# A change to a kernel

A Trainium2 kernel in Tile for eight cores. Each change is traced through the code before it is run; then its result is given, and at the end why.

## The inputs

From the reference program:

~~~python
D_MODEL = 1024
BATCH = 1
SEQ = 512
DEPTH = 2
GRID_W = 64
CTX_LEN = 256
N_MIXERS = 2
N_POOL_GROUPS = 4
POOL_WINDOWS = (2, 4, 8, 16)
POOL_GROUP_DIM = D_MODEL // N_POOL_GROUPS
HEAD_DIM = 128
N_Q_HEADS = D_MODEL // HEAD_DIM
N_KV_HEADS = 2
Q_PER_KV = N_Q_HEADS // N_KV_HEADS
QKV_DIM = (N_Q_HEADS + 2 * N_KV_HEADS) * HEAD_DIM
ROPE_THETA = 10000.0
Q_BLOCK = 128
D_FF = 4 * D_MODEL
N_MOD = 6
EPS = 1e-6
N_POOL_LAYERS = (DEPTH + 1) // 2
N_ATTN_LAYERS = DEPTH // 2
kernel_name = 'hybrid_pool_attn_dit_block'
_drawn_inputs = setup_float32
def setup_float32(seed: int = 0) -> dict:
    key = jax.random.key(0)
    ks = jax.random.split(key, 20)
    f32 = jnp.float32
    nrm = lambda k, shape: jax.random.normal(k, shape, f32)
    gain = lambda k, shape: 1.0 + 0.05 * nrm(k, shape)
    return {
        'x': nrm(ks[0], (BATCH, SEQ, D_MODEL)),
        'c': nrm(ks[1], (BATCH, D_MODEL)),
        'ctx': nrm(ks[2], (BATCH, CTX_LEN, D_MODEL)),
        'c_ctx': nrm(ks[3], (D_MODEL,)),
        'w_ada': nrm(ks[4], (DEPTH, D_MODEL, N_MOD * D_MODEL)) * (0.5 * D_MODEL ** -0.5),
        'b_ada': 0.01 * nrm(ks[5], (DEPTH, N_MOD * D_MODEL)),
        'g_mix_pre': gain(ks[6], (DEPTH, D_MODEL)),
        'g_mix_post': gain(ks[7], (DEPTH, D_MODEL)),
        'g_mlp_pre': gain(ks[8], (DEPTH, D_MODEL)),
        'g_mlp_post': gain(ks[9], (DEPTH, D_MODEL)),
        'w_pool': nrm(ks[10], (N_POOL_LAYERS, N_POOL_GROUPS, POOL_GROUP_DIM, POOL_GROUP_DIM)) * POOL_GROUP_DIM ** -0.5,
        'pool_scale': 1.0 + 0.1 * nrm(ks[11], (N_POOL_LAYERS, D_MODEL)),
        'w_qkv': nrm(ks[12], (N_ATTN_LAYERS, D_MODEL, QKV_DIM)) * D_MODEL ** -0.5,
        'g_q': gain(ks[13], (N_ATTN_LAYERS, HEAD_DIM)),
        'g_k': gain(ks[14], (N_ATTN_LAYERS, HEAD_DIM)),
        'w_o': nrm(ks[15], (N_ATTN_LAYERS, D_MODEL, D_MODEL)) * D_MODEL ** -0.5,
        'w_mlp_in': nrm(ks[16], (DEPTH, D_MODEL, D_FF)) * D_MODEL ** -0.5,
        'w_mlp_out': nrm(ks[17], (DEPTH, D_FF, D_MODEL)) * D_FF ** -0.5,
    }
def setup_float32(seed=0):
    import zlib
    import numpy as np
    out = dict(_drawn_inputs(seed))
    spreads = {}
    factors = {'g_mix_pre': 3.306, 'g_mix_post': 2.891, 'g_mlp_post': 2.846, 'g_q': 8.0, 'g_k': 8.0}
    for name, (base, spread) in spreads.items():
        noise = np.random.default_rng([zlib.crc32(name.encode()), seed]).standard_normal(out[name].shape)
        drawn = base * np.exp(spread * noise) if base else spread * noise
        out[name] = __import__('jax').numpy.asarray(drawn.astype(out[name].dtype))
    for name, factor in factors.items():
        out[name] = (out[name] * factor).astype(out[name].dtype)
    return out
def setup_inputs():
    return {k: jnp.asarray(v).astype(jnp.bfloat16) for k, v in setup_float32(0).items()}
~~~

## The kernel

This version passes the check below. Parts that the changes do not touch are left out, as marked.

~~~python
import numpy as np
import concourse.bass as bass
from concourse import mybir
N = 8
SLOTS = 15
BULK = 3
GRID_W = 64
WINDOWS = (2, 4, 8, 16)
def input_shard_spec():
    return {"w_ada": (None, None, ("core_a", "core_b", "hbm"))}
def _window_starts(p):
    return min(max(64 * p - 8, 0), 432), min(max(32 * p - 8, 0), 208)
def _pool_tables():
    t = np.zeros((N, 128, 480), np.float32)
    for p in range(N):
        for (start, rows, base, L, own, n, col) in (
            (_window_starts(p)[0], 80, 0, 512, 64 * p, 64, 0),
            (_window_starts(p)[1], 48, 80, 256, 32 * p, 32, 64),
        ):
            for i in range(n):
                tok = own + i
                for g, w in enumerate(WINDOWS):
# ... lines 23 to 28 left out
def _rope_tables():
    t = np.zeros((N, 128, 128), np.float32)
    inv = (10000.0 ** (-np.arange(0, 64, 2, dtype=np.float64) / 64))
    for p in range(N):
        tok = 64 * p + np.arange(64)
        row, col = tok // GRID_W, tok % GRID_W
        for d in range(128):
            ang = (row if d < 64 else col) * inv[d % 32]
            t[p, d, :64] = np.cos(ang)
            t[p, d, 64:] = np.sin(ang)
    return t
def _rotation():
    t = np.zeros((128, 128), np.float16)
    for d in range(128):
        if d % 64 < 32:
            t[d + 32, d] = -1.0
        else:
            t[d - 32, d] = 1.0
    return t
class _Order:
    def __init__(self, idle):
        self.now, self.at, self.tasks, self.idle = 0.0, {}, [], idle
    def add(self, prio, gen, ready=0.0):
        self.tasks.append([prio, gen, ready])
    def later(self, delay, fn):
        def once():
            fn()
            return
            yield
        self.tasks.append([-1, once(), self.now + delay])
    def event(self, key, delay):
        self.at[key] = self.now + delay
    def run(self):
        while self.tasks:
            when = lambda t: t[2] if isinstance(t[2], float) else self.at.get(t[2], 1e9)
            ready = [t for t in self.tasks if when(t) <= self.now]
            if ready:
                t = min(ready, key=lambda t: t[0])
            else:
                t = min(self.tasks, key=lambda t: (when(t), t[0]))
                assert when(t) < 1e9, [t[2] for t in self.tasks]
                self.idle(when(t) - self.now)
                self.now = when(t)
            try:
                got = next(t[1])
                t[2] = got if isinstance(got, tuple) else self.now + float(got)
            except StopIteration:
                self.tasks.remove(t)
def kernel(tc, ins, outs):
    nc = tc.nc
    bf, f16, f32 = mybir.dt.bfloat16, mybir.dt.float16, mybir.dt.float32
    A, Op, X = mybir.ActivationFunctionType, mybir.AluOpType, mybir.AxisListType.X
    out = outs[0]
    SCALE = 128.0 ** -0.5
# ... lines 83 to 91 left out
    ):
        def ps(tag, shape, dt=f32):
            return psum.tile(shape, dt, name=tag, tag=tag, bufs={"big": 3, "mid": 2, "acc": 2, "sml": 1}[tag])
        def wk(tag, shape, dt, bufs):
            return work.tile(shape, dt, name=tag, tag=tag, bufs=bufs)
        def idle(gap):
            count = int((gap - 0.2) / 0.09)
            if count > 0:
                t = ps("sml", [128, 128])
                for _ in range(count):
                    nc.tensor.matmul(t[:], lhsT=ones[:], rhs=neg[:], start=True, stop=True)
        order = _Order(idle)
        def mm(o, lhsT, rhs, start, stop):
            cols = 1
            for d in rhs.shape[1:]:
                cols *= d
            order.now += max(0.026, cols * 0.000513)
            nc.tensor.matmul(o, lhsT=lhsT, rhs=rhs, start=start, stop=stop)
        nc.scalar.preload_act_table_set("natural_log_exp_and_others")
        pid_sp = nc.sync.partition_id()
# ... lines 112 to 115 left out
        cv = one.tile([16, 128], bf, name="cv")
        nc.sync.dma_start(out=cv[0:8, :], in_=ins["c"][0].rearrange("(a b) -> a b", b=128))
        nc.scalar.dma_start(out=cv[8:16, :], in_=ins["c_ctx"][:].rearrange("(a b) -> a b", b=128))
        idb = one.tile([128, 128], bf, name="idb")
# ... lines 120 to 122 left out
        def load(dst, src, limit=True):
            d = nc.sync.dma_start(out=dst, in_=src)
            if limit and len(bulk) >= BULK:
                tc.add_manual_dep(d.ins, bulk[-BULK].ins.name, mybir.DependencyInfo(mybir.DependencyClass.Sync, mybir.DependencyReason.DATA), reason="queue depth")
            bulk.append(d)
        def slot(shape):
            return wts.tile(shape, bf, name="slot", tag="slot", bufs=SLOTS)
        def rows(src, parts, width):
            per = 2048 // width
            ts = []
            for k in range(0, parts, per):
                t = slot([128, per, width])
                for h in range(0, per, per // 2):
                    load(t[:, h : h + per // 2], src(k + h, per // 2).rearrange("(k p) f -> p k f", p=128))
                ts.append(t)
            return lambda k: ts[k // per][:, k % per]
        def load_ada(i, limit):
            ts = []
            for k in (0, 2, 4, 6):
                t = wts.tile([128, 2, 768], bf, name="ada", tag="ada", bufs=4)
                load(t[:], ins["w_ada"][i, k * 128 : (k + 2) * 128, :].rearrange("(k p) f -> p k f", p=128), limit)
                ts.append(t)
            return ts
        ada0 = load_ada(0, False)
        xs = one.tile([128, 1024], bf, name="xs")
# ... lines 148 to 150 left out
        v1 = one.tile([96, 128], bf, name="v1")
        nc.scalar.dma_start(out=v1[:], in_=ins["b_ada"][:, :].rearrange("l (a b) -> (l a) b", b=128))
        ptab = one.tile([128, 5, 96], f16, name="ptab")
        nc.scalar.dma_start(out=ptab[:], in_=pool_tab[bass.ds(pid_act, 1), :, :].rearrange("o p (g t) -> (o p) g t", g=5))
        v2 = one.tile([74, 128], bf, name="v2")
# ... lines 156 to 160 left out
        rope = one.tile([128, 2, 64], f32, name="rope")
        nc.scalar.dma_start(out=rope[:], in_=rope_tab[bass.ds(pid_act, 1), :, :].rearrange("o p (a f) -> (o p) a f", a=2))
        rot = one.tile([128, 128], f16, name="rot")
# ... lines 164 to 168 left out
        def load_in(i):
            win[i] = rows(lambda k, m: ins["w_mlp_in"][i, k * 128 : (k + m) * 128, bass.ds(pid_sp * 512, 512)], 8, 512)
        def load_out(i):
            wout[i] = rows(lambda k, m: ins["w_mlp_out"][i, bass.ds(pid_sp * 512 + k * 128, m * 128), :], 4, 1024)
        load_in(0)
        ada1 = load_ada(1, True)
        held = len(bulk)
# ... lines 176 to 181 left out
        ones = one.tile([128, 128], bf, name="ones")
        nc.vector.memset(ones[:], 1.0)
        neg = one.tile([128, 128], bf, name="neg")
        nc.vector.memset(neg[:], -1.0)
        eps = one.tile([128, 1], f32, name="eps")
        nc.vector.memset(eps[:], 1e-6)
        U3, U2 = (0, 1, 2), (0, 1)
        CH = {0: ((0, 4), (4, 8)), 1: ((0, 8),), 2: ((0, 8),)}
        mods_all = [one.tile([128, 8, 12], f32, name=f"mods_all{i}") for i in range(2)]
        mods_own = [one.tile([128, 12], f32, name=f"mods_own{i}") for i in range(2)]
        h_all = [{u: [one.tile([128, 8, (b - a) * n], f16, name=f"h_all{i}{u}{a}") for a, b in CH[u]] for u in us} for i, us in ((0, U3), (1, U2))]
        p_all = [{u: [one.tile([128, 8, 2 * n], bf, name=f"p_all{i}{u}{j}") for j in range(4)] for u in us} for i, us in ((0, U3), (1, U2))]
        k_all = [one.tile([128, 2, 8, n], f16, name=f"k_all{u}") for u in U3]
        v_all = [one.tile([128, 2, 8, n], bf, name=f"v_all{u}") for u in U3]
        o_all = [one.tile([128, 8, 256], bf, name=f"o_all{u}") for u in U2]
# ... lines 197 to 200 left out
        with tc.collective(replica_groups=[list(range(N))], shared_outs=[t[:] for t in shared], sems=48) as cc:
            sems = iter(cc.sems)
            def gather(dst, src, pattern="R p f -> S p R f"):
                s = next(sems)
                return s, cc.remote_dma_broadcast_einops(dst, src, remote_sem=s, repeat=pattern), dst
            def alltoall(dst, src):
                s = next(sems)
                return s, cc.remote_dma_broadcast_einops(dst, src, remote_sem=s, rearrange="R p S f -> S p R f"), dst
            def arrive(t):
                cc.wait_inc(t[0], t[1], acquire=[t[2]])
            def ada_mods(i, w):
                mp = ps("sml", [128, 6, 2, 2])
                for k in range(8):
                    for j in range(6):
                        mm(mp[:, j], w[k // 2][:, k % 2, j * 128 : (j + 1) * 128], sil[:, k], k == 0 and j == 0, k == 7 and j == 5)
                nc.vector.tensor_reduce(mods_own[i][:], mp[:].rearrange("p j c h -> p (j c) h"), axis=X, op=Op.add)
                return gather(mods_all[i][:], mods_own[i][:])
            with tc.manual_schedule(engines={mybir.EngineType.PE, mybir.EngineType.DVE}):
                cT_ps = ps("mid", [128, 16], bf)
                nc.tensor.transpose(cT_ps[:], cv[:], idb[0:16, 0:16])
                cT = one.tile([128, 16], f32, name="cT")
                nc.vector.tensor_copy(cT[:], cT_ps[:])
                sg = one.tile([128, 16], f32, name="sg")
# ... lines 224 to 227 left out
                sil = one.tile([128, 8, 2, 2], bf, name="sil")
# ... lines 229 to 231 left out
                b_ps = ps("mid", [128, 96], bf)
                nc.tensor.transpose(b_ps[:], v1[:], idb[0:96, 0:96])
                bT = one.tile([128, 2, 48], f32, name="bT")
# ... lines 235 to 238 left out
                g_ps = ps("mid", [128, 74], bf)
                nc.tensor.transpose(g_ps[:], v2[:], idb[0:74, 0:74])
                gT = one.tile([128, 74], f32, name="gT")
                nc.vector.tensor_copy(gT[:], g_ps[:])
                junk = one.tile([128, 1024], bf, name="junk")
                ss = one.tile([128, 1], f32, name="ss")
                sp = one.tile([128, 2], f32, name="sp")
# ... lines 246 to 249 left out
                nc.scalar.activation(ss[:], ss[:], A.Exp, scale=-0.5)
                nc.vector.tensor_scalar(out=ptab[:, 0:4, :], in0=ptab[:, 0:4, :], scalar1=ss[:], scalar2=None, op0=Op.mult)
                idle(2.1)
                pd = []
                for u in U3:
                    t = ps("big", [128, 8, 2, n])
# ... lines 256 to 259 left out
                psq = one.tile([128, 8, 128], bf, name="psq")
                ps2 = one.tile([128, 8], f32, name="ps2")
# ... lines 262 to 264 left out
            def gv(j, i):
                return gT[:, 16 * j + 8 * i : 16 * j + 8 * i + 8].unsqueeze(2).to_broadcast([128, 8, 2])
            def mod_vectors(i):
                arrive(mx_[i])
                mall = mods_all[i][:].rearrange("p r (j c) -> p (r j) c", c=2)
                v = {nm: one.tile([128, 8, 2], f32, name=f"{nm}_{i}") for nm in ("a1", "g1", "a2", "g2")}
                def plus(o, j, k=1):
                    nc.vector.tensor_tensor(o, mall[:, 8 * j : 8 * (j + k)], bT[:, i, 8 * j : 8 * (j + k)].unsqueeze(2).to_broadcast([128, 8 * k, 2]), op=Op.add)
                def times(nm, j):
                    nc.vector.tensor_tensor(v[nm][:], v[nm][:], gv(j, i), op=Op.mult)
                mv[i] = v
                plus(v["a1"][:], 1)
                times("a1", 0)
                yield
                plus(v["g1"][:], 2)
                times("g1", 1)
                if i == 0:
                    nc.vector.tensor_tensor(v["g1"][:], v["g1"][:], gT[:, 64:72].unsqueeze(2).to_broadcast([128, 8, 2]), op=Op.mult)
                plus(v["a2"][:], 4)
                times("a2", 2)
                v["s2"] = one.tile([128, 8, 2], f16, name=f"s2_{i}")
                plus(v["s2"][:], 3)
                plus(v["g2"][:], 5)
                times("g2", 3)
                if i == 1:
                    v["s1"] = one.tile([128, 8, 2], f32, name="s1_1")
                    plus(v["s1"][:], 0)
                    v["S1"] = one.tile([128, 2, 8, n], f16, name="S1")
                    for c in range(2):
                        nc.vector.tensor_copy(v["S1"][:, c], v["s1"][:, :, c].unsqueeze(2).to_broadcast([128, 8, n]))
            def col(v, u):
                return v[:, :, u // 2].unsqueeze(2).to_broadcast([128, 8, n])
            def stats(sq, lhsT=None):
                t = ps("sml", [128, n])
                for c in range(8):
                    mm(t[:], ones[:] if lhsT is None else lhsT[:, c], sq[:, c, :], c == 0, c == 7)
                r = wk("r", [128, n], f32, 3)
                nc.scalar.activation(r[:], t[:], A.Ln, scale=1.0 / 1024, bias=eps[:])
                nc.scalar.activation(r[:], r[:], A.Exp, scale=-0.5)
                return r[:].unsqueeze(1).to_broadcast([128, 8, n])
            def norm(src, g, u, lhsT=None):
                sq = wk("sq", [128, 8, n], bf, 3)
                nc.scalar.activation(sq[:], src, A.Square)
                z = wk("z", [128, 8, n], f32, 4)
                nc.vector.tensor_tensor(z[:], src, col(g, u), op=Op.mult)
                yield 0.65
                r = stats(sq, lhsT)
                return z, r
            def post_norm(u, y, g, xin, xout, lhsT=None):
                z, r = yield from norm(y, g, u, lhsT)
                nc.vector.tensor_tensor(z[:], z[:], r, op=Op.mult)
                nc.vector.tensor_tensor(xout, z[:], xin, op=Op.add)
            x1 = [one.tile([128, 8, n], f32, name=f"x1{u}") for u in U3]
            x2 = [one.tile([128, 8, n], f32, name=f"x2{u}") for u in U3]
            x3 = [one.tile([128, 8, n], f32, name=f"x3{u}") for u in U2]
            hx, px, kx, vx = {}, {}, {}, {}
            def mlp_input(i, u, x):
                z, r = yield from norm(x, mv[i]["a2"], u)
                if i == 0:
                    order.event(("stats", u), 0.0)
                hx[i, u] = []
                for (a, b), dst in zip(CH[u], h_all[i][u]):
                    h = wk(f"h{b - a}", [128, (b - a) * n], f16, 3)
                    nc.vector.tensor_tensor(h[:].rearrange("p (c t) -> p c t", t=n), z[:, a:b], r[:, a:b], op=Op.mult)
                    def send(dst=dst, h=h, b=b):
                        hx[i, u].append(gather(dst[:], h[:]))
                        if b == CH[u][0][1]:
                            order.event(("h", i, u), (2.0 if i == 0 else 1.4) + (0.0 if u == 0 else 0.9))
                        if (i, u, b) == (0, 0, 4):
                            hold.append(cc.last_trigger)
                    order.later(1.0 + 0.025 * b, send)
            hold = []
            def start(u):
                dT = wk("dT", [128, 8, n], f16, 3)
                nc.vector.tensor_tensor(dT[:], pd[u][:, :, 0], col(mv[0]["a1"], u), op=Op.mult)
                yield 0.45
                y = ps("mid" if u else "acc", [128, 8, n])
                for c in range(8):
                    g, e = c // 2, c % 2
                    for k in range(2):
                        mm(y[:, c], wpool[:, g, k, e * 128 : (e + 1) * 128], dT[:, 2 * g + k], k == 0, k == 1)
                yield from post_norm(u, y[:], mv[0]["g1"], pd[u][:, :, 1], x1[u][:], psq)
                yield 1.7
                yield from mlp_input(0, u, x1[u][:])
            bias = [one.tile([128, 4, 2], f32, name=f"bias{i}") for i in range(2)]
            def shift_bias(i):
                t = ps("sml", [128, 4, 2])
                for f in range(4):
                    for k in range(8):
                        mm(t[:, f], win[i](k)[:, f * 128 : (f + 1) * 128], mv[i]["s2"][:, k], k == 0, k == 7)
                nc.vector.tensor_copy(bias[i][:], t[:])
                yield 0.0
            def mlp(i, u):
                yield ("h", i, u)
                banks = [ps("big", [128, k, 8 * n]) for k in (2, 1, 1)]
                up = [banks[0][:, 0], banks[0][:, 1], banks[1][:, 0], banks[2][:, 0]]
                act = wk("act", [128, 4, 8 * n], bf, 2)
                def evac(f):
                    r = wk("relu", [128, 8 * n], f16, 3)
                    nc.scalar.activation(r[:], up[f], A.Relu, bias=bias[i][:, f, u // 2 : u // 2 + 1])
                    nc.vector.tensor_tensor(act[:, f], r[:], r[:], op=Op.mult)
                pieces = list(zip(CH[u], h_all[i][u], hx[i, u]))
                for j, ((a, b), t, x) in enumerate(pieces):
                    arrive(x)
                    hv = t[:].rearrange("p r (c t) -> p r c t", t=n)
                    for f in range(4):
                        for k in range(a, b):
                            mm(up[f].rearrange("p (r t) -> p r t", t=n), win[i](k)[:, f * 128 : (f + 1) * 128], hv[:, :, k - a, :],
                               k == 0 and f != 1, k == 7 and f != 0)
                        if b == 8 and f > 0:
                            for e in (0, 1) if f == 1 else (f,):
                                evac(e)
                        yield 0.0
                px[i, u] = []
                order.event(("up", i, u), 0.0)
                yield 0.0
                for j in range(4):
                    po = wk("po", [128, 8, 2, n], bf, 5)
                    dn = ps("mid", [128, 2, 8 * n])
                    for f in range(4):
                        for c in range(2):
                            mm(dn[:, c], wout[i](f)[:, (2 * j + c) * 128 : (2 * j + c + 1) * 128], act[:, f], f == 0 and c == 0, f == 3 and c == 1)
                    pov, dnv = po[:].rearrange("p r c t -> p c r t"), dn[:].rearrange("p c (r t) -> p c r t", t=n)
                    if j % 2 == 0:
                        nc.scalar.copy(pov, dnv)
                    else:
                        nc.vector.tensor_copy(pov, dnv)
                    def send(j=j, po=po):
                        px[i, u].append(alltoall(p_all[i][u][j][:], po[:].rearrange("p r c t -> p r (c t)")))
                        order.event(("p", i, u, j), 1.9 if i == 0 else 1.3)
                        if j == 3:
                            order.event(("sent", i, u), 0.0)
                    order.later(0.85, send)
                    yield 0.0
            def sum_parts(i, u):
                yield ("p", i, u, 0)
                m = ps("acc", [128, 8, n])
                for j in range(4):
                    yield ("p", i, u, j)
                    arrive(px[i, u][j])
                    for r in range(8):
                        mm(m[:, 2 * j : 2 * j + 2].rearrange("p c t -> p (c t)"), idb[:], p_all[i][u][j][:, r, :], r == 0, r == 7)
                return m
            gcos = one.tile([128, 2, 64], f32, name="gcos")
            rq = one.tile([128, 2, 128], f16, name="rq")
            def head_consts():
                for j in range(2):
                    nc.vector.tensor_scalar(out=rq[:, j], in0=rot[:], scalar1=gT[:, 72 + j : 73 + j], scalar2=None, op0=Op.mult)
                    nc.vector.tensor_scalar(out=gcos[:, j], in0=rope[:, 0], scalar1=gT[:, 72 + j : 73 + j], scalar2=None, op0=Op.mult)
                yield 0.0
            def head_norm(src, heads):
                w = heads * n
                sq = wk("sq", [128, 256], bf, 3)[:, 0:w]
                nc.scalar.activation(sq, src, A.Square)
                yield 0.45 if heads == 2 else 0.65
                t = ps("mid", [128, w])
                mm(t[:], ones[:], sq, True, True)
                r = wk("hr", [128, 256], f32, 2)[:, 0:w]
                nc.scalar.activation(r, t[:], A.Ln, scale=1.0 / 128, bias=eps[:])
                nc.scalar.activation(r, r, A.Exp, scale=-0.5)
                qn = wk("qn", [128, 256], f16, 2)[:, 0:w]
                nc.vector.tensor_tensor(qn, src, r, op=Op.mult)
                return qn
            def rotate(qn, heads, j, u, out_t):
                w = heads * n
                rp = ps("mid", [128, w])
                mm(rp[:], rq[:, j], qn, True, True)
                sl = slice(n * u, n * u + n)
                t1 = wk("t1", [128, 256], f32, 2)[:, 0:w].rearrange("p (h t) -> p h t", t=n)
                nc.vector.tensor_tensor(t1, qn.rearrange("p (h t) -> p h t", t=n), gcos[:, j, sl].unsqueeze(1).to_broadcast([128, heads, n]), op=Op.mult)
                t2 = wk("t2", [128, 256], f32, 2)[:, 0:w].rearrange("p (h t) -> p h t", t=n)
                nc.vector.tensor_tensor(t2, rp[:].rearrange("p (h t) -> p h t", t=n), rope[:, 1, sl].unsqueeze(1).to_broadcast([128, heads, n]), op=Op.mult)
                nc.vector.tensor_tensor(out_t, t1, t2, op=Op.add)
            h1 = [one.tile([128, 8, n], f16, name=f"h1{u}") for u in U3]
            qT = [one.tile([128, 8, n], f16, name=f"qT{u}") for u in U2]
            vt = [one.tile([128, 2, 2, 128], bf, name=f"vt{u}") for u in U3]
            def middle(u):
                m = yield from sum_parts(0, u)
                yield from post_norm(u, m[:], mv[0]["g2"], x1[u][:], x2[u][:])
                yield 1.7
                yield ("mv", 1)
                z, r = yield from norm(x2[u][:], mv[1]["a1"], u)
                hz = wk("hz", [128, 8, n], f16, 2)
                nc.vector.tensor_tensor(hz[:], z[:], r, op=Op.mult)
                nc.vector.tensor_tensor(h1[u][:], hz[:], mv[1]["S1"][:, u // 2], op=Op.add)
                order.event(("h1", u), 1.7)
            def keys_values(u):
                yield ("h1", u)
                kv = ps("big", [128, 4, n])
                for j in (2, 3, 0, 1):
                    for k in range(8):
                        mm(kv[:, j], wkv(k)[:, j * 128 : (j + 1) * 128], h1[u][:, k], k == 0, k == 7)
                vo = wk("vo", [128, 2, n], bf, 2)
                nc.scalar.copy(vo[:], kv[:, 2:4])
                def send_v():
                    vx[u] = gather(v_all[u][:], vo[:], "R p h t -> S p h R t")
                    order.event(("v", u), 2.2)
                order.later(0.5, send_v)
                order.event(("kv", u), 0.1)
                kn = yield from head_norm(kv[:, 0:2].rearrange("p h t -> p (h t)"), 2)
                ko = wk("ko", [128, 2, n], f16, 2)
                if u < 2:
                    yield 1.1
                    rotate(kn, 2, 1, u, ko[:])
                else:
                    nc.vector.tensor_scalar(out=ko[:].rearrange("p h t -> p (h t)"), in0=kn, scalar1=gT[:, 73:74], scalar2=None, op0=Op.mult)
                yield 0.7 if u < 2 else 1.2
                kx[u] = gather(k_all[u][:], ko[:], "R p h t -> S p h R t")
                order.event(("k", u), 2.1)
            def queries(u):
                yield ("h1", u)
                q = ps("big", [128, 8, n])
                for j in range(8):
                    for k in range(8):
                        mm(q[:, j], wq(k)[:, j * 128 : (j + 1) * 128], h1[u][:, k], k == 0, k == 7)
                    if j % 2:
                        yield 0.0
                qn = yield from head_norm(q[:].rearrange("p h t -> p (h t)"), 8)
                yield 1.6
                rotate(qn, 8, 0, u, qT[u][:])
                order.event(("q", u), 1.3)
            def values(u):
                yield ("v", u)
                arrive(vx[u])
                t = ps("mid", [128, 2, 2, 128], bf)
                for hk in range(2):
                    for j in range(2):
                        nc.tensor.transpose(t[:, hk, j], v_all[u][:, hk, 4 * j : 4 * j + 4].rearrange("p r t -> p (r t)"), idb[:])
                nc.vector.tensor_copy(vt[u][:], t[:])
            mxs = one.tile([128, 2, 2, 2], f32, name="mxs")
            mq = one.tile([128, 4], f32, name="mq")
            dg = one.tile([128, 4, 128], bf, name="dg")
            def qtile(u, hk):
                return qT[u][:, 4 * hk : 4 * hk + 4].rearrange("p h t -> p (h t)")
            def keys(ku, hk):
                return k_all[ku][:, hk].rearrange("p r t -> p (r t)")
            def maxima():
                yield ("kv", 2)
                yield ("k", 0)
                arrive(kx[0])
                yield ("k", 1)
                arrive(kx[1])
                for u in U2:
                    yield ("q", u)
                    for hk in range(2):
                        s = ps("big", [128, 2, 256])
                        for ku in range(2):
                            mm(s[:, ku], qtile(u, hk), keys(ku, hk), True, True)
                        nc.vector.reduce_max(mxs[:, u, hk, 0:1], s[:].rearrange("p a b -> p (a b)"), axis=X)
                        yield 0.0
                yield ("k", 2)
                arrive(kx[2])
                with tc.manual_schedule(engines={mybir.EngineType.DVE}):
                    for u in U2:
                        s = ps("big", [128, 2, 256])
                        for hk in range(2):
                            mm(s[:, hk], qtile(u, hk), keys(2, hk), True, True)
                        for hk in range(2):
                            t = 2 * u + hk
                            nc.vector.reduce_max(mxs[:, u, hk, 1:2], s[:, hk], axis=X)
                            nc.vector.tensor_tensor(mq[:, t : t + 1], mxs[:, u, hk, 0:1], mxs[:, u, hk, 1:2], op=Op.max)
                            nc.vector.tensor_scalar(out=dg[:, t], in0=idb[:], scalar1=mq[:, t : t + 1], scalar2=None, op0=Op.mult)
                            order.event(("m", u, hk), 0.9 + 0.65 * t)
            def attend(u):
                yield ("m", u, 0)
                pT = wk("pT", [128, 2, 6, 128], f16, 2)
                for hk in range(2):
                    yield ("m", u, hk)
                    s = ps("big", [128, 4, 128])
                    for c in range(4):
                        mm(s[:, c], k_all[c // 2][:, hk, 4 * (c % 2) : 4 * (c % 2) + 4].rearrange("p r t -> p (r t)"), qtile(u, hk), True, False)
                        mm(s[:, c], neg[:], dg[:, 2 * u + hk], False, True)
                    nc.scalar.activation(pT[:, hk, 0:4], s[:], A.Exp, scale=SCALE)
                s = ps("big", [128, 2, 2, 128])
                for hk in range(2):
                    for c in range(2):
                        mm(s[:, hk, c], k_all[2][:, hk, 4 * c : 4 * c + 4].rearrange("p r t -> p (r t)"), qtile(u, hk), True, False)
                        mm(s[:, hk, c], neg[:], dg[:, 2 * u + hk], False, True)
                nc.scalar.activation(pT[:, :, 4:6], s[:], A.Exp, scale=SCALE)
                yield 0.9
                o = ps("mid", [128, 2, 2, 128])
                for hk in range(2):
                    for a in range(2):
                        for c in range(6):
                            mm(o[:, a, hk], ones[:] if a else vt[c // 2][:, hk, c % 2], pT[:, hk, c], c == 0, c == 5)
                rs = wk("rs", [128, 256], f32, 2)
                nc.scalar.activation(rs[:], o[:, 1].rearrange("p h q -> p (h q)"), A.Ln)
                nc.scalar.activation(rs[:], rs[:], A.Exp, scale=-1.0)
                oT = wk("oT", [128, 8, n], bf, 2)
                nc.vector.tensor_tensor(oT[:].rearrange("p h t -> p (h t)"), o[:, 0].rearrange("p h q -> p (h q)"), rs[:], op=Op.mult)
                yield 1.3
                y = ps("acc", [128, 8, n])
                for c in range(8):
                    for h in range(8):
                        mm(y[:, c], wo(h)[:, c * 128 : (c + 1) * 128], oT[:, h], h == 0, h == 7)
                    if c % 2:
                        yield 0.0
                yield from post_norm(u, y[:], mv[1]["g1"], x2[u][:], x3[u][:])
                yield 1.7
                yield from mlp_input(1, u, x3[u][:])
            def final(u):
                m = yield from sum_parts(1, u)
                x4 = wk("x4", [128, 8, n], bf, 2)
                yield from post_norm(u, m[:], mv[1]["g2"], x3[u][:], x4[:])
                yield 1.7
                if u == 0:
                    yield ("sent", 1, 1)
                f = ps("acc", [128, 256], bf)
                for c in range(8):
                    nc.tensor.transpose(f[32 * (c // 2) : 32 * (c // 2) + 32, (c % 2) * 128 : (c % 2) * 128 + 128], x4[:, c], idb[:])
                oo = wk("oo", [128, 256], bf, 2)
                nc.vector.tensor_copy(oo[:], f[:])
                yield 0.5
                arrive(gather(o_all[u][:], oo[:]))
                for q in range(4):
                    eng = nc.sync if q % 2 == 0 else nc.scalar
                    eng.dma_start(
                        out=out[0, :, q * 256 : q * 256 + 256].rearrange("(r w t) f -> w t r f", w=2, t=n)[u],
                        in_=o_all[u][32 * q : 32 * q + 32])
            def vectors(i):
                if i == 1:
                    yield ("up", 0, 0)
                    mx_[1] = ada_mods(1, ada1)
                    yield 6.0
                yield from ((0.0 for _ in mod_vectors(i)))
                order.event(("mv", 1), 0.0)
            first = mod_vectors(0)
            next(first)
            order.now = 11.9
            def rest():
                for _ in first:
                    pass
                yield 0.9
                yield from head_consts()
                yield ("stats", 0)
                yield from shift_bias(0)
            order.add(0, start(0), 11.5)
            order.add(1, start(1), 11.51)
            order.add(3, rest(), 11.505)
            order.add(2, start(2), 11.52)
            order.add(3.5, vectors(1), 11.5)
            for u in U3:
                order.add(30 + u, mlp(0, u), 11.5)
                order.add(6 - u, middle(u), 11.5)
                order.add(4 if u == 2 else 40.1 + u / 8, keys_values(u), 11.5)
                order.add(44 + u, values(u), 11.5)
            for u in U2:
                order.add(42 + u, queries(u), 11.5)
                order.add(8 + u, attend(u), 11.5)
                order.add(40 + u, mlp(1, u), 11.5)
                order.add(46 + u if u == 0 else 39, final(u), 11.5)
            order.add(7, maxima(), 11.5)
            def late_bias():
                yield ("kv", 2)
                yield from shift_bias(1)
            order.add(45.5, late_bias(), 11.5)
            with tc.manual_schedule(engines={mybir.EngineType.PE}):
                order.run()
~~~

## The check

Each version is built for the chip and then run in the instruction-level simulator with its race detector on. The run must end, and the outputs must be finite and agree with the reference within bounds. A version can fail by a data race, a semaphore race, a deadlock, NaN or inf, wrong values, a read of memory that it has not written, or a refusal by the build. The simulator fills memory that was never written with NaN and refuses most reads of bytes that still belong to an earlier tile. Tile gives a tile its slot at its first write; tiles of one tag take their slots in the order in which the code first writes them, while other ready work may be reordered; a deadlock over slots is found when the kernel is built.

## Change 1, to the kernel above

~~~diff
--- before.py
+++ after.py
@@ -46,8 +46,14 @@
             t[d - 32, d] = 1.0
     return t
 class _Order:
+    TICK, PHASE = 3.413, 1.51
     def __init__(self, idle):
-        self.now, self.at, self.tasks, self.idle = 0.0, {}, [], idle
+        self.now, self.at, self.tasks, self.idle, self.cols = 0.0, {}, [], idle, {}
+    def matmul(self, cols):
+        t = int((self.now - self.PHASE) / self.TICK)
+        warm = [self.cols.get(t - k, 0) >= 3060 for k in (1, 2)]
+        self.cols[t] = self.cols.get(t, 0) + cols
+        return max(0.0265, cols * ((0.000513 if warm[1] else 0.000417) if warm[0] else 0.000833))
     def add(self, prio, gen, ready=0.0):
         self.tasks.append([prio, gen, ready])
     def later(self, delay, fn):
@@ -94,18 +100,25 @@
             return psum.tile(shape, dt, name=tag, tag=tag, bufs={"big": 3, "mid": 2, "acc": 2, "sml": 1}[tag])
         def wk(tag, shape, dt, bufs):
             return work.tile(shape, dt, name=tag, tag=tag, bufs=bufs)
+        spare = [None]
         def idle(gap):
-            count = int((gap - 0.2) / 0.09)
-            if count > 0:
-                t = ps("sml", [128, 128])
-                for _ in range(count):
-                    nc.tensor.matmul(t[:], lhsT=ones[:], rhs=neg[:], start=True, stop=True)
+            end = order.now + gap - 0.15
+            if gap < 0.3:
+                return
+            if spare[0] is None:
+                spare[0] = ps("sml", [128, 160])
+            while order.now < end:
+                order.now += order.matmul(128)
+                nc.tensor.matmul(spare[0][:, 32:160], lhsT=ones[:], rhs=neg[:], start=True, stop=True)
+        def stat_tile():
+            t, spare[0] = spare[0], None
+            return ps("sml", [128, 160]) if t is None else t
         order = _Order(idle)
         def mm(o, lhsT, rhs, start, stop):
             cols = 1
             for d in rhs.shape[1:]:
                 cols *= d
-            order.now += max(0.026, cols * 0.000513)
+            order.now += order.matmul(cols)
             nc.tensor.matmul(o, lhsT=lhsT, rhs=rhs, start=start, stop=stop)
         nc.scalar.preload_act_table_set("natural_log_exp_and_others")
         pid_sp = nc.sync.partition_id()
@@ -249,7 +262,8 @@
                 nc.scalar.activation(ss[:], ss[:], A.Ln, scale=1.0 / 1024, bias=eps[:])
                 nc.scalar.activation(ss[:], ss[:], A.Exp, scale=-0.5)
                 nc.vector.tensor_scalar(out=ptab[:, 0:4, :], in0=ptab[:, 0:4, :], scalar1=ss[:], scalar2=None, op0=Op.mult)
-                idle(2.1)
+                order.now = 8.9
+                idle(2.35)
                 pd = []
                 for u in U3:
                     t = ps("big", [128, 8, 2, n])
@@ -295,11 +309,11 @@
             def col(v, u):
                 return v[:, :, u // 2].unsqueeze(2).to_broadcast([128, 8, n])
             def stats(sq, lhsT=None):
-                t = ps("sml", [128, n])
+                t = stat_tile()[:, 0:n]
                 for c in range(8):
-                    mm(t[:], ones[:] if lhsT is None else lhsT[:, c], sq[:, c, :], c == 0, c == 7)
+                    mm(t, ones[:] if lhsT is None else lhsT[:, c], sq[:, c, :], c == 0, c == 7)
                 r = wk("r", [128, n], f32, 3)
-                nc.scalar.activation(r[:], t[:], A.Ln, scale=1.0 / 1024, bias=eps[:])
+                nc.scalar.activation(r[:], t, A.Ln, scale=1.0 / 1024, bias=eps[:])
                 nc.scalar.activation(r[:], r[:], A.Exp, scale=-0.5)
                 return r[:].unsqueeze(1).to_broadcast([128, 8, n])
             def norm(src, g, u, lhsT=None):
@@ -307,7 +321,7 @@
                 nc.scalar.activation(sq[:], src, A.Square)
                 z = wk("z", [128, 8, n], f32, 4)
                 nc.vector.tensor_tensor(z[:], src, col(g, u), op=Op.mult)
-                yield 0.65
+                yield 0.6
                 r = stats(sq, lhsT)
                 return z, r
             def post_norm(u, y, g, xin, xout, lhsT=None):
@@ -329,22 +343,22 @@
                     def send(dst=dst, h=h, b=b):
                         hx[i, u].append(gather(dst[:], h[:]))
                         if b == CH[u][0][1]:
-                            order.event(("h", i, u), (2.0 if i == 0 else 1.4) + (0.0 if u == 0 else 0.9))
+                            order.event(("h", i, u), (1.9 if i == 0 else 1.5) + (0.0 if u == 0 else 0.9))
                         if (i, u, b) == (0, 0, 4):
                             hold.append(cc.last_trigger)
-                    order.later(1.0 + 0.025 * b, send)
+                    order.later(1.0 + 0.05 * (b - 4), send)
             hold = []
             def start(u):
                 dT = wk("dT", [128, 8, n], f16, 3)
                 nc.vector.tensor_tensor(dT[:], pd[u][:, :, 0], col(mv[0]["a1"], u), op=Op.mult)
-                yield 0.45
+                yield 0.6
                 y = ps("mid" if u else "acc", [128, 8, n])
                 for c in range(8):
                     g, e = c // 2, c % 2
                     for k in range(2):
                         mm(y[:, c], wpool[:, g, k, e * 128 : (e + 1) * 128], dT[:, 2 * g + k], k == 0, k == 1)
                 yield from post_norm(u, y[:], mv[0]["g1"], pd[u][:, :, 1], x1[u][:], psq)
-                yield 1.7
+                yield 1.55
                 yield from mlp_input(0, u, x1[u][:])
             bias = [one.tile([128, 4, 2], f32, name=f"bias{i}") for i in range(2)]
             def shift_bias(i):
@@ -416,7 +430,7 @@
                 w = heads * n
                 sq = wk("sq", [128, 256], bf, 3)[:, 0:w]
                 nc.scalar.activation(sq, src, A.Square)
-                yield 0.45 if heads == 2 else 0.65
+                yield 0.45 if heads == 2 else 0.6
                 t = ps("mid", [128, w])
                 mm(t[:], ones[:], sq, True, True)
                 r = wk("hr", [128, 256], f32, 2)[:, 0:w]
@@ -441,13 +455,13 @@
             def middle(u):
                 m = yield from sum_parts(0, u)
                 yield from post_norm(u, m[:], mv[0]["g2"], x1[u][:], x2[u][:])
-                yield 1.7
+                yield 1.55
                 yield ("mv", 1)
                 z, r = yield from norm(x2[u][:], mv[1]["a1"], u)
                 hz = wk("hz", [128, 8, n], f16, 2)
                 nc.vector.tensor_tensor(hz[:], z[:], r, op=Op.mult)
                 nc.vector.tensor_tensor(h1[u][:], hz[:], mv[1]["S1"][:, u // 2], op=Op.add)
-                order.event(("h1", u), 1.7)
+                order.event(("h1", u), 1.6)
             def keys_values(u):
                 yield ("h1", u)
                 kv = ps("big", [128, 4, n])
@@ -458,8 +472,8 @@
                 nc.scalar.copy(vo[:], kv[:, 2:4])
                 def send_v():
                     vx[u] = gather(v_all[u][:], vo[:], "R p h t -> S p h R t")
-                    order.event(("v", u), 2.2)
-                order.later(0.5, send_v)
+                    order.event(("v", u), 1.6)
+                order.later(0.4, send_v)
                 order.event(("kv", u), 0.1)
                 kn = yield from head_norm(kv[:, 0:2].rearrange("p h t -> p (h t)"), 2)
                 ko = wk("ko", [128, 2, n], f16, 2)
@@ -468,11 +482,14 @@
                     rotate(kn, 2, 1, u, ko[:])
                 else:
                     nc.vector.tensor_scalar(out=ko[:].rearrange("p h t -> p (h t)"), in0=kn, scalar1=gT[:, 73:74], scalar2=None, op0=Op.mult)
-                yield 0.7 if u < 2 else 1.2
+                yield 0.6 if u < 2 else 1.2
+                order.event(("ko", u), 0.0)
                 kx[u] = gather(k_all[u][:], ko[:], "R p h t -> S p h R t")
-                order.event(("k", u), 2.1)
+                order.event(("k", u), 1.25 if u == 2 else 1.8)
             def queries(u):
                 yield ("h1", u)
+                if u == 1:
+                    yield ("ko", 2)
                 q = ps("big", [128, 8, n])
                 for j in range(8):
                     for k in range(8):
@@ -482,15 +499,16 @@
                 qn = yield from head_norm(q[:].rearrange("p h t -> p (h t)"), 8)
                 yield 1.6
                 rotate(qn, 8, 0, u, qT[u][:])
-                order.event(("q", u), 1.3)
+                order.event(("q", u), 1.15)
             def values(u):
+                yield ("ko", 2)
                 yield ("v", u)
                 arrive(vx[u])
                 t = ps("mid", [128, 2, 2, 128], bf)
                 for hk in range(2):
                     for j in range(2):
                         nc.tensor.transpose(t[:, hk, j], v_all[u][:, hk, 4 * j : 4 * j + 4].rearrange("p r t -> p (r t)"), idb[:])
-                nc.vector.tensor_copy(vt[u][:], t[:])
+                nc.scalar.copy(vt[u][:], t[:])
             mxs = one.tile([128, 2, 2, 2], f32, name="mxs")
             mq = one.tile([128, 4], f32, name="mq")
             dg = one.tile([128, 4, 128], bf, name="dg")
@@ -498,33 +516,32 @@
                 return qT[u][:, 4 * hk : 4 * hk + 4].rearrange("p h t -> p (h t)")
             def keys(ku, hk):
                 return k_all[ku][:, hk].rearrange("p r t -> p (r t)")
-            def maxima():
-                yield ("kv", 2)
-                yield ("k", 0)
-                arrive(kx[0])
-                yield ("k", 1)
-                arrive(kx[1])
-                for u in U2:
-                    yield ("q", u)
+            def maxima(u):
+                yield ("ko", 2)
+                for ku in range(2):
+                    yield ("k", ku)
+                    if u == 0:
+                        arrive(kx[ku])
+                yield ("q", u)
+                for hk in range(2):
+                    s = ps("big", [128, 2, 256])
+                    for ku in range(2):
+                        mm(s[:, ku], qtile(u, hk), keys(ku, hk), True, True)
+                    nc.vector.reduce_max(mxs[:, u, hk, 0:1], s[:].rearrange("p a b -> p (a b)"), axis=X)
+                    yield 0.0
+                yield ("k", 2)
+                if u == 0:
+                    arrive(kx[2])
+                with tc.manual_schedule(engines={mybir.EngineType.DVE}):
+                    s = ps("big", [128, 2, 256])
                     for hk in range(2):
-                        s = ps("big", [128, 2, 256])
-                        for ku in range(2):
-                            mm(s[:, ku], qtile(u, hk), keys(ku, hk), True, True)
-                        nc.vector.reduce_max(mxs[:, u, hk, 0:1], s[:].rearrange("p a b -> p (a b)"), axis=X)
-                        yield 0.0
-                yield ("k", 2)
-                arrive(kx[2])
-                with tc.manual_schedule(engines={mybir.EngineType.DVE}):
-                    for u in U2:
-                        s = ps("big", [128, 2, 256])
-                        for hk in range(2):
-                            mm(s[:, hk], qtile(u, hk), keys(2, hk), True, True)
-                        for hk in range(2):
-                            t = 2 * u + hk
-                            nc.vector.reduce_max(mxs[:, u, hk, 1:2], s[:, hk], axis=X)
-                            nc.vector.tensor_tensor(mq[:, t : t + 1], mxs[:, u, hk, 0:1], mxs[:, u, hk, 1:2], op=Op.max)
-                            nc.vector.tensor_scalar(out=dg[:, t], in0=idb[:], scalar1=mq[:, t : t + 1], scalar2=None, op0=Op.mult)
-                            order.event(("m", u, hk), 0.9 + 0.65 * t)
+                        mm(s[:, hk], qtile(u, hk), keys(2, hk), True, True)
+                    for hk in range(2):
+                        t = 2 * u + hk
+                        nc.vector.reduce_max(mxs[:, u, hk, 1:2], s[:, hk], axis=X)
+                        nc.vector.tensor_tensor(mq[:, t : t + 1], mxs[:, u, hk, 0:1], mxs[:, u, hk, 1:2], op=Op.max)
+                        nc.vector.tensor_scalar(out=dg[:, t], in0=idb[:], scalar1=mq[:, t : t + 1], scalar2=None, op0=Op.mult)
+                        order.event(("m", u, hk), 1.15 + 0.82 * hk)
             def attend(u):
                 yield ("m", u, 0)
                 pT = wk("pT", [128, 2, 6, 128], f16, 2)
@@ -541,18 +558,20 @@
                         mm(s[:, hk, c], k_all[2][:, hk, 4 * c : 4 * c + 4].rearrange("p r t -> p (r t)"), qtile(u, hk), True, False)
                         mm(s[:, hk, c], neg[:], dg[:, 2 * u + hk], False, True)
                 nc.scalar.activation(pT[:, :, 4:6], s[:], A.Exp, scale=SCALE)
+                yield 0.85
+                o, l = ps("mid", [128, 2, 128]), ps("mid", [128, 2, 128])
+                for hk in range(2):
+                    for c in range(6):
+                        mm(l[:, hk], ones[:], pT[:, hk, c], c == 0, c == 5)
+                rs = wk("rs", [128, 256], f32, 2)
+                nc.scalar.activation(rs[:], l[:].rearrange("p h q -> p (h q)"), A.Ln)
+                nc.scalar.activation(rs[:], rs[:], A.Exp, scale=-1.0)
+                for hk in range(2):
+                    for c in range(6):
+                        mm(o[:, hk], vt[c // 2][:, hk, c % 2], pT[:, hk, c], c == 0, c == 5)
+                oT = wk("oT", [128, 8, n], bf, 2)
+                nc.vector.tensor_tensor(oT[:].rearrange("p h t -> p (h t)"), o[:].rearrange("p h q -> p (h q)"), rs[:], op=Op.mult)
                 yield 0.9
-                o = ps("mid", [128, 2, 2, 128])
-                for hk in range(2):
-                    for a in range(2):
-                        for c in range(6):
-                            mm(o[:, a, hk], ones[:] if a else vt[c // 2][:, hk, c % 2], pT[:, hk, c], c == 0, c == 5)
-                rs = wk("rs", [128, 256], f32, 2)
-                nc.scalar.activation(rs[:], o[:, 1].rearrange("p h q -> p (h q)"), A.Ln)
-                nc.scalar.activation(rs[:], rs[:], A.Exp, scale=-1.0)
-                oT = wk("oT", [128, 8, n], bf, 2)
-                nc.vector.tensor_tensor(oT[:].rearrange("p h t -> p (h t)"), o[:, 0].rearrange("p h q -> p (h q)"), rs[:], op=Op.mult)
-                yield 1.3
                 y = ps("acc", [128, 8, n])
                 for c in range(8):
                     for h in range(8):
@@ -560,23 +579,23 @@
                     if c % 2:
                         yield 0.0
                 yield from post_norm(u, y[:], mv[1]["g1"], x2[u][:], x3[u][:])
-                yield 1.7
+                yield 1.55
                 yield from mlp_input(1, u, x3[u][:])
             def final(u):
                 m = yield from sum_parts(1, u)
                 x4 = wk("x4", [128, 8, n], bf, 2)
                 yield from post_norm(u, m[:], mv[1]["g2"], x3[u][:], x4[:])
                 yield 1.7
-                if u == 0:
-                    yield ("sent", 1, 1)
                 f = ps("acc", [128, 256], bf)
                 for c in range(8):
                     nc.tensor.transpose(f[32 * (c // 2) : 32 * (c // 2) + 32, (c % 2) * 128 : (c % 2) * 128 + 128], x4[:, c], idb[:])
                 oo = wk("oo", [128, 256], bf, 2)
                 nc.vector.tensor_copy(oo[:], f[:])
-                yield 0.5
-                arrive(gather(o_all[u][:], oo[:]))
+                yield 0.45
+                sent = [gather(o_all[u][64 * a : 64 * a + 64], oo[64 * a : 64 * a + 64]) for a in range(2)]
                 for q in range(4):
+                    if q % 2 == 0:
+                        arrive(sent[q // 2])
                     eng = nc.sync if q % 2 == 0 else nc.scalar
                     eng.dma_start(
                         out=out[0, :, q * 256 : q * 256 + 256].rearrange("(r w t) f -> w t r f", w=2, t=n)[u],
@@ -590,7 +609,6 @@
                 order.event(("mv", 1), 0.0)
             first = mod_vectors(0)
             next(first)
-            order.now = 11.9
             def rest():
                 for _ in first:
                     pass
@@ -598,25 +616,26 @@
                 yield from head_consts()
                 yield ("stats", 0)
                 yield from shift_bias(0)
-            order.add(0, start(0), 11.5)
-            order.add(1, start(1), 11.51)
-            order.add(3, rest(), 11.505)
-            order.add(2, start(2), 11.52)
-            order.add(3.5, vectors(1), 11.5)
+            t0 = 11.75
+            order.add(0, start(0), t0)
+            order.add(1, start(1), t0 + 0.01)
+            order.add(3, rest(), t0 + 0.005)
+            order.add(2, start(2), t0 + 0.02)
+            order.add(3.5, vectors(1), t0)
             for u in U3:
-                order.add(30 + u, mlp(0, u), 11.5)
-                order.add(6 - u, middle(u), 11.5)
-                order.add(4 if u == 2 else 40.1 + u / 8, keys_values(u), 11.5)
-                order.add(44 + u, values(u), 11.5)
+                order.add(30 + u, mlp(0, u), t0)
+                order.add(9 - u, middle(u), t0)
+                order.add(4 if u == 2 else 50 + u, keys_values(u), t0)
+                order.add(53, values(u), t0)
             for u in U2:
-                order.add(42 + u, queries(u), 11.5)
-                order.add(8 + u, attend(u), 11.5)
-                order.add(40 + u, mlp(1, u), 11.5)
-                order.add(46 + u if u == 0 else 39, final(u), 11.5)
-            order.add(7, maxima(), 11.5)
+                order.add(52 + 2 * u, queries(u), t0)
+                order.add(5 + 15 * u, maxima(u), t0)
+                order.add(6 + 15 * u, attend(u), t0)
+                order.add(40 + u, mlp(1, u), t0)
+                order.add(39 - u, final(u), t0)
             def late_bias():
-                yield ("kv", 2)
+                yield ("m", 0, 1)
                 yield from shift_bias(1)
-            order.add(45.5, late_bias(), 11.5)
+            order.add(55, late_bias(), t0)
             with tc.manual_schedule(engines={mybir.EngineType.PE}):
                 order.run()
~~~

### Trace

1. Hunks in order.
 - `_Order.matmul`: a host-side clock model with `cols` per tick. No device buffer.
 - `idle`: keeps one `spare[0]` tile, `ps("sml", [128, 160])`, and writes columns 32:160. `stat_tile` hands that tile over. `mm` uses the new clock.
 - Setup: `order.now = 8.9` and `idle(2.35)`.
 - `stats`: takes `stat_tile()[:, 0:n]`, tag "sml" (bufs 1).
 - Delays change in `norm`, `mlp_input`, `start`, `head_norm`, `middle`, `keys_values`.
 - New event ("ko", u). `queries(1)` and `values` wait on ("ko", 2). `values` copies through ScalarE.
 - `maxima(u)` is split per unit, tags "big", `mxs`, `mq`, `dg`; u == 0 does the arrivals of `kx`.
 - `attend`: `o` and `l` become two "mid" tiles, with the denominator first.
 - `final`: two half gathers over 64 partitions each, two semaphores instead of one per unit.
 - Priorities change, `t0 = 11.75`, and `late_bias` now waits on ("m", 0, 1).

2. PSUM space. Tags big 3, mid 2, acc 2, sml 1 make 8 banks. `[128, 160]` f32 is 640 bytes, one bank. `o` and `l` are 1 KiB each. The total is unchanged at 8 of 8.

3. Can an idle write spoil a stats sum in the shared bank? The Trainium skill's PSUM page says a first matmul clears has_written bits over the whole bank. Idle writes use `start=True` on 32:160, but `stat_tile` sets `spare[0]` to None before the eight `mm` calls, and `stats` has no yield. The next idle must take a new tile, which waits for ScalarE's Ln to read the old one. The sum is safe.

4. `attend`: `l` is written, Ln reads it, then `o` is written. Nothing else takes "mid" between them, and two slots suffice. `l[:, 1]` with `c == 0` clears bits of the finished `l[:, 0]`, whose data stays. Values are as before.

5. `maxima(1)` does no arrive. Can it run ahead of `maxima(0)`? Both wait on the same k events, and priority 5 goes before 20. `queries(0)` (52, no "ko" wait) precedes `queries(1)` (54), so ("q", 0) comes first. `arrive(kx[2])` in u == 0 is traced first. `mxs[:, u, hk]` columns are per unit. No unwritten read here.

6. `values` at priority 53 must write `vt` before `attend(0)` reads it. ("v", 2) comes about 2.0 after the copy of `kv(2)`. ("k", 2) comes later, and ("m", 0, 1) is at least 1.97 after that. `queries(1)` at 54 does not outrank `values`. The write is traced first.

7. `mlp(1, 0)` holds three "big" tiles across yields, and `attend(1)` outranks it. Do they overlap? Counting from ("ko", 2) at T: `queries(1)` ends near T+2.5, ("q", 1) is near T+5.6, and `attend(1)` finishes its scores near T+9. ("h", 1, 0) follows attend(0)'s PV, `wo`, two norms and a send, near T+14. They stay apart by a few microseconds on this clock.

8. `final`: the halves write `o_all[u][0:64]` and `[64:128]`; q 0 and 1 read 0:64 after `arrive(sent[0])`, q 2 and 3 read 64:128 after `arrive(sent[1])`. Gathers: 2 mods, 5 unit-gathers of h (u=0 with two chunks, so 7), 20 alltoalls, 6 k/v, 4 finals, which is 39 of 48 semaphores. It fits.

9. The "sml" tag has other users: `ada_mods` and `shift_bias` still call `ps("sml", ...)` directly and never look at `spare[0]`. Can either run while a spare is outstanding? One slot serves the tag, and PE order is fixed by `tc.manual_schedule(engines={mybir.EngineType.PE})`.
 - `shift_bias(0)`: `yield ("stats", 0)` is set immediately after the `stats` of `mlp_input(0, 0)` with no yield between, so `spare[0]` is None. While it is ready, `run` never calls `self.idle`. No conflict there.

10. `ada_mods(1)`: `yield ("up", 0, 0)`. Clock, with n = 32:
 - `start(0)`: 11.75 + 0.6 = 12.35; 16 matmuls to about 12.8; first stats near 13.4–13.6; + 1.55 + 0.6 gives the second stats near 15.75–15.96, event ("stats", 0).
 - `shift_bias(0)`: 32 matmuls, about 0.85, to 16.8.
 - `start(1)` and `start(2)` second stats follow, to about 17.2. These are the last `stats` calls of this phase.
 - Sends: u = 0 at about 16.96 and 17.16; u = 1 and 2 at + 1.0 + 0.05·4 = 1.2, so about 18.2 and 18.4. ("h", 0, 0) = 16.96 + 1.9 = 18.86.
 From 17.2 the next task is near 18.2, a gap of about 1.0, above the 0.3 cut. `idle` finds `spare[0] is None`, allocates a spare and writes it. The later gap of about 0.46 reuses it.

11. At 18.86 `mlp(0, 0)` runs and sets ("up", 0, 0); it yields 0.0, and `vectors(1)` at priority 3.5 beats 30. `ada_mods(1)` does `mp = ps("sml", [128, 6, 2, 2])` and writes it. `middle` cannot have called `stats`: it waits on ("p", 0, u, 0), which `mlp` sends only after its down projection. So the spare is still held.

12. Later, `middle(0)`'s `stats` takes that same old spare, writes columns 0:32 and lets ScalarE read it. The spare's release therefore depends on PE matmuls after `mp`'s first write, while that write needs the spare's only slot. PE program order is fixed, so this is a cycle. In the old code each idle tile ended inside `idle`, so no such hold existed.

13. Does the estimate's slack matter? A gap of 1.0 against a 0.3 cut leaves wide margin, and even the 18.4 to 18.86 gap would create the spare. `late_bias` has the same hazard if a gap of 0.3 opens between middle's last stats and ("m", 0, 1); that one is less certain.

14. Weighing: the unprinted lines concern setup before the run and do not touch this span. The remaining suspicions closed. The slot cycle on "sml" between the held spare and `ada_mods(1)` is independent of hardware timing, since the order is fixed on the host clock. The forecast is a deadlock found when the kernel is built.

Verdict before the run: it deadlocks (chance of passing: 12 in 100).

### Result

The version deadlocked.

~~~text
concourse.bass_interp.DeadlockException: Deadlock detected!
Tile slot_200 (needed by I-201, InstDMACopy from kernel.py::137) is waiting for a slot of tag 'slot' (without tag= or offset=, a tile's tag is its name) of pool 'wts' (bufs=15); all of that tag's slots are held by slot_147, slot_150, slot_161, slot_164, slot_167, slot_170, slot_173, slot_176, slot_179, slot_182, slot_185, slot_188, slot_191, slot_194, slot_197.
Tile sml_741 (needed by I-742, InstMatmult from kernel.py::122) is waiting for a slot of tag 'sml' (without tag= or offset=, a tile's tag is its name) of pool 'psum' (bufs=1); all of that tag's slots are held by sml_669.
If the tiles on a line above must be live at the same time, raise bufs= for their tag or give some of them another tag.
Core 0, ins I-202, InstDMACopy from kernel.py::137 deadlocked waiting for instruction I-201, InstDMACopy from kernel.py::137 to start in instruction I-202
Core 0, ins I-204, InstDMACopy from kernel.py::137 deadlocked waiting for instruction I-202, InstDMACopy from kernel.py::137 to start in instruction I-204
Core 0, ins I-208, InstDMACopy from kernel.py::137 deadlocked waiting for instruction I-207, InstDMACopy from kernels/t
~~~

## Trying a fix

Step 12 holds, with steps 9 to 11: sml_669 is the held spare, sml_741 is `mp` of `ada_mods(1)`, and I-742 its first matmul in `mm`. The slot_200 line follows from the stall. Dropping the spare inside `ps` also covers both `shift_bias` calls.

~~~diff
--- before.py
+++ after.py
@@ -98,4 +98,6 @@
     ):
         def ps(tag, shape, dt=f32):
+            if tag == "sml":
+                spare[0] = None
             return psum.tile(shape, dt, name=tag, tag=tag, bufs={"big": 3, "mid": 2, "acc": 2, "sml": 1}[tag])
         def wk(tag, shape, dt, bufs):
~~~

Once `ps` hands out a new "sml" tile, no later matmul can touch the old spare, so its slot is freed by work already queued. `idle` assigns `spare[0]` after `ps` returns, and `stat_tile` still reuses a live spare. PSUM stays at 8 banks and 39 semaphores. The remaining risk is a second slot cycle, on "big" or "mid", that this one hid; the estimates of step 7 make it unlikely. Chance of passing: 84 in 100.

The patched version passed the check.

The run confirms that dropping the spare in `ps` cures the slot cycle, and no second fault showed. Nothing in the message names `ada_mods(1)`; that reading rests on the trace's clock. The `shift_bias` cover was not tested alone, and the patched version was not run on a chip. `stats` keeps its handover; direct callers give it up and take a fresh tile once the spare's queued matmuls are done.

## Why change 1 failed

The rule is the stated one on slots: a tile gets its slot at its first write, in code order. With one "sml" slot and a fixed PE order, a new tile's first write may not stand ahead of the old tile's last use. Before the change each `idle` tile had its last use inside `idle`, so a direct `ps("sml", ...)` call always found an earlier tile whose uses were already queued.

On a chip. The build stops while the instructions are being ordered, so no program exists and nothing reaches a chip.

The trace in hindsight. The trace's forecast was right. Steps 9 to 12 decided it: the direct callers of the tag, the spare left over after the last `stats`, and the PE order. They hold, but the clock in step 10 runs a little early.

The 39 semaphores of 48 in step 8 and the 0.85 of `shift_bias(0)` recount. Step 10 leaves out that `start(1)` and `start(2)` each put 16 matmuls on the clock, without a yield, before the first `stats` of `start(0)`. If the run begins at `t0`, as the step assumes, those stats start near 13.6 and the second ones near 16.0, and ("h", 0, 0) comes near 19.1, not 18.86. A gap of about 1 after the last `stats` remains, so the conclusion stands.

Step 7 rests on estimated times. Step 14 sets the unprinted lines aside, though the setup call of `ada_mods` for layer 0 is likely among them, at an unknown place relative to `idle(2.35)`. The result shows the deadlock on "sml", whichever direct caller met it. The `late_bias` hazard of step 13 was not run by itself; in the patched version `ps` drops the spare for that caller too, so it is gone there. The pass also bears out that no cycle over "big" stops the build, as step 7 estimated.

To carry over. When a change lets a tile of a one-slot tag outlive the helper that made it, list every other caller of that tag and check, in the fixed engine order, whether one first writes a new tile before the held tile's last use.
